# A change to a kernel

A Trainium2 kernel in Tile. Each change is traced through the code before it is run; then its result is given, and at the end why.

## The inputs

From the reference program:

~~~python
D_MODEL = 2048
BATCH = 1
SEQ = 256
DEPTH = 2
HEAD_DIM = 128
ROT_DIM = HEAD_DIM // 4
ROPE_THETA = 500000.0
NORM_EPS = 1e-6
D_FF = 4 * D_MODEL
D_PLE = 256
N_A_LAYERS = DEPTH // 2
N_B_LAYERS = DEPTH - N_A_LAYERS
QBLOCK = 128
NEG_INF = -1e30
FORCE_SCORE = 1e9
TINY = 1e-20
DILATED_GROUPS = ((128, 1), (512, 4), (2048, 16))
HEADS_PER_GROUP_A = D_MODEL // (2 * HEAD_DIM)
NSA_HEADS = D_MODEL // HEAD_DIM
NSA_KV_GROUPS = 4
CMP_LEN = 32
CMP_STRIDE = 16
CMP_HIDDEN = 2 * HEAD_DIM
SLC_LEN = 64
SLC_TOP_N = 16
WIN_LEN = 512
N_NSA_BRANCH = 3
kernel_name = "yoco_dilated_nsa_hybrid"
_drawn_inputs = setup_inputs
def setup_inputs(seed: int = 0) -> dict:
    key = jax.random.key(seed)
    ks = jax.random.split(key, 24)
    f32 = jnp.float32
    def nrm(k, shape, fan_in, scale=1.0):
        return jax.random.normal(k, shape, f32) * (scale * fan_in ** -0.5)
    def gain(k, shape):
        return 1.0 + 0.02 * jax.random.normal(k, shape, f32)
    GA = len(DILATED_GROUPS)
    a_in_cols = 3 * GA * HEADS_PER_GROUP_A * HEAD_DIM
    a_out_rows = HEADS_PER_GROUP_A * HEAD_DIM
    b_q_cols = NSA_HEADS * HEAD_DIM + N_NSA_BRANCH * NSA_HEADS
    kv_cols = 6 * NSA_KV_GROUPS * HEAD_DIM
    return {
        "x": jax.random.normal(ks[0], (BATCH, SEQ, D_MODEL), f32),
        "p": jax.random.normal(ks[1], (DEPTH, BATCH, SEQ, D_PLE), f32),
        "a_w_in": nrm(ks[2], (N_A_LAYERS, D_MODEL, a_in_cols), D_MODEL),
        "a_w_out": nrm(ks[3], (N_A_LAYERS, a_out_rows, D_MODEL), a_out_rows),
        "b_w_qg": nrm(ks[4], (N_B_LAYERS, D_MODEL, b_q_cols), D_MODEL),
        "b_w_out": nrm(ks[5], (N_B_LAYERS, NSA_HEADS * HEAD_DIM, D_MODEL), NSA_HEADS * HEAD_DIM),
        "kv_norm_g": gain(ks[6], (D_MODEL,)),
        "w_kv_shared": nrm(ks[7], (D_MODEL, kv_cols), D_MODEL),
        "cmp_pe_k": 0.1 * jax.random.normal(ks[8], (CMP_LEN, HEAD_DIM), f32),
        "cmp_w1_k": nrm(ks[9], (CMP_LEN * HEAD_DIM, CMP_HIDDEN), CMP_LEN * HEAD_DIM),
        "cmp_w2_k": nrm(ks[10], (CMP_HIDDEN, HEAD_DIM), CMP_HIDDEN, 2.0),
        "cmp_pe_v": 0.1 * jax.random.normal(ks[11], (CMP_LEN, HEAD_DIM), f32),
        "cmp_w1_v": nrm(ks[12], (CMP_LEN * HEAD_DIM, CMP_HIDDEN), CMP_LEN * HEAD_DIM),
        "cmp_w2_v": nrm(ks[13], (CMP_HIDDEN, HEAD_DIM), CMP_HIDDEN, 2.0),
        "attn_norm_g": gain(ks[14], (DEPTH, D_MODEL)),
        "mlp_norm_g": gain(ks[15], (DEPTH, D_MODEL)),
        "mlp_w1": nrm(ks[16], (DEPTH, D_MODEL, D_FF), D_MODEL),
        "mlp_w2": nrm(ks[17], (DEPTH, D_FF, D_MODEL), D_FF, 0.5),
        "ple_norm_g": gain(ks[18], (DEPTH, D_MODEL)),
        "ple_w_gate": nrm(ks[19], (DEPTH, D_MODEL, D_MODEL), D_MODEL),
        "ple_w_proj": nrm(ks[20], (DEPTH, D_PLE, D_MODEL), D_PLE, 0.5),
        "final_norm_g": gain(ks[21], (D_MODEL,)),
    }
def setup_inputs(seed=0):
    import zlib
    import numpy as np
    out = dict(_drawn_inputs(seed))
    spreads = {}
    factors = {'kv_norm_g': 6.148,
     'cmp_pe_k': 4.098,
     'attn_norm_g': 6.448,
     'mlp_norm_g': 3.634,
     'ple_norm_g': 64.0,
     'final_norm_g': 7.596,
     'cmp_pe_v': 8.0}
    for name, (base, spread) in spreads.items():
        noise = np.random.default_rng([zlib.crc32(name.encode()), seed]).standard_normal(out[name].shape)
        drawn = base * np.exp(spread * noise) if base else spread * noise
        out[name] = __import__('jax').numpy.asarray(drawn.astype(out[name].dtype))
    for name, factor in factors.items():
        out[name] = (out[name] * factor).astype(out[name].dtype)
    return out
~~~

## The kernel

This version passes the check below. Parts that the changes do not touch are left out, as marked.

~~~python
import math
from contextlib import ExitStack
import numpy as np
import concourse.bass as bass
import concourse.tile as tile
from concourse import mybir
from concourse._compat import with_exitstack
F32 = mybir.dt.float32
F32R = mybir.dt.float32r
AF = mybir.ActivationFunctionType
ALU = mybir.AluOpType
P = 128
D = 2048
T = 256
KT = D // P
DH = 128
EPS = 1e-6
SCALE = DH ** -0.5
NEG = -1e30
TINY = 1e-20
HA = 8
NGA = 3
HB = 16
GB = 4
NFB = 4
CH = 1024
ROPE_SWAP = [(j + 16) % 32 for j in range(32)]
DMA_AHEAD = 7
SPLIT_AHEAD = 3
RAW_BUFS, HI_BUFS, LO_BUFS = 4, 6, 5
G_ATTN, G_MLP, G_PLE, G_KV, G_FIN = 0, 2, 4, 6, 7
def f32(ap):
    return ap.bitcast(F32)
class Program:
    def __init__(self):
        self.steps, self.active, self.waiting, self.after = [], [], [], []
    def op(self, fn):
        self.steps.append((None, fn))
    def chunk(self, src, fn):
        self.steps.append((src, fn))
    def collect(self, fn):
        kept, self.steps = self.steps, []
        fn()
        got, self.steps = self.steps, kept
        return got
    def advance(self):
        started, self.waiting = self.waiting, []
        going = []
        for g in self.active + started:
            try:
                (self.after if next(g) == "tensor" else going).append(g)
            except StopIteration:
                pass
        self.active = going
    def finish_tensor(self):
        after, self.after = self.after, []
        for g in after:
            self.begin(g)
    def until(self, cond):
        for _ in range(100):
            if cond():
                return
            self.advance()
            self.finish_tensor()
        raise RuntimeError("a step waits for what no earlier step makes")
    def begin(self, g):
        try:
            next(g)
            self.active.append(g)
        except StopIteration:
            pass
    def run(self, load, copy, sub):
        srcs = [s for s, _ in self.steps if s is not None]
        raw, hi, lo = {}, {}, {}
        loaded = at = copied = subbed = 0
        for src, fn in self.steps:
            if src is None:
                g = fn()
                if g is not None:
                    self.begin(g)
                continue
# ... lines 82 to 90 left out
            while copied < loaded and copied <= at + ahead + (ahead > 0):
                hi[copied] = copy(copied, raw[copied])
                copied += 1
            while subbed < copied and subbed <= at + ahead:
                lo[subbed] = sub(subbed, raw.pop(subbed), hi[subbed])
                subbed += 1
            if not starting:
                self.advance()
            self.waiting += fn(hi.pop(at), lo.pop(at)) or []
            self.finish_tensor()
            at += 1
        self.until(lambda: not self.active and not self.waiting)
@with_exitstack
def kernel_body(ctx: ExitStack, tc: tile.TileContext, a: dict, out: bass.AP):
# ... lines 105 to 107 left out
    const = ctx.enter_context(tc.tile_pool(name="const", bufs=1))
    xpool = ctx.enter_context(tc.tile_pool(name="x", bufs=1))
    stat = ctx.enter_context(tc.tile_pool(name="stat", bufs=2))
    tmp = ctx.enter_context(tc.tile_pool(name="tmp", bufs=2))
    xap = ctx.enter_context(tc.tile_pool(name="xa", bufs=KT))
    wpool = ctx.enter_context(tc.tile_pool(name="w", bufs=4))
    pspool = ctx.enter_context(tc.tile_pool(name="ps", bufs=1, space=bass.MemoryType.PSUM))
    cur = {}
    def open_pool(key):
        es = ExitStack()
        cur[key] = es.enter_context(tc.tile_pool(name=key, reuse_waits="tile", bufs=1))
        cur[key + "/es"] = es
    def close_pool(key):
        cur.pop(key)
        cur.pop(key + "/es").close()
    def bank():
        return pspool.tile([P, 512], F32, tag="mm", name="mm", bufs=4)
    def banks2():
        return pspool.tile([P, 2, 512], F32, tag="at", name="at", bufs=2)
    gains = const.tile([P, 8, KT], F32, name="gains")
    nc.scalar.dma_start(gains, a["gains"])
    xp = [xpool.tile([P, 2 * T], F32, name=f"x{j}") for j in range(KT // 2)]
    x = [xp[k // 2][:, k % 2 * T:(k % 2 + 1) * T] for k in range(KT)]
    ones = const.tile([P, P], F32, name="ones")
    nc.vector.memset(ones, 1.0)
    ident = const.tile([P, P], F32, name="ident")
    ropeC = const.tile([32, T], F32, name="ropeC")
    ropeS = const.tile([32, T], F32, name="ropeS")
    pair = const.tile([P, 64], F32, name="pair")
    warm = const.tile([P, 1], F32, name="warm")
    nc.scalar.copy(warm, ones[:, :1])
    def load_x(j, half=None):
        c = slice(0, 2 * T) if half is None else slice(half * T, (half + 1) * T)
        nc.sync.dma_start(xp[j][:, c], a["xT"][:, j * 2 * T:(j + 1) * 2 * T][:, c])
    def load(n, src):
        t = wpool.tile([P, CH], F32, tag="raw", name="raw", bufs=RAW_BUFS)
        for c in pieces(n):
            nc.sync.dma_start(t[:, c], src[:, c])
        if n < KT // 2 - 1:
            load_x(n + 1)
        return t
    def pieces(n):
        return [slice(0, CH // 2), slice(CH // 2, CH)] if n == 0 else [slice(0, CH)]
    def copy(n, t):
        hi = wpool.tile([P, CH], F32R, tag="hi", name="whi", bufs=HI_BUFS)
        for c in pieces(n):
            nc.scalar.copy(hi[:, c], t[:, c])
        return hi
    def sub(n, t, hi):
        lo = wpool.tile([P, CH], F32R, tag="lo", name="wlo", bufs=LO_BUFS)
        for c in pieces(n):
            nc.vector.tensor_sub(lo[:, c], t[:, c], f32(hi)[:, c])
        return lo
    class Norm:
        def __init__(self):
            self.acc, self.n, self.done, self.r = None, 0, 0, None
        def square(self, k, eng=None):
            s = stat.tile([P, T], F32, tag="acc", name="acc") if self.n == 0 else \
                tmp.tile([P, T], F32, tag="sq", name="sq", bufs=3)
            if self.n == 0:
                self.acc = s
            if eng is None:
                nc.scalar.activation(s, x[k], AF.Square)
            else:
                eng.tensor_mul(s, x[k], x[k])
            self.n += 1
            return s
        def add(self, s, eng=None):
            if s is not self.acc:
                (eng or nc.vector).tensor_add(self.acc, self.acc, s)
            self.done += 1
        def column(self, parts):
            ps = banks2()[:, 0, :] if parity[0] else bank()
            for j in range(2):
                for i, p in enumerate(parts):
                    nc.tensor.matmul(ps[:, j:j + 1], p[:, j * P:(j + 1) * P], ones[:, :1],
                                     start=i == 0, stop=i == len(parts) - 1)
            return ps
        def root(self, ps):
            self.v, self.z = (stat.tile([P, 2], F32, tag=n, name=n) for n in ("sv", "sz"))
            nc.vector.tensor_scalar(self.v, ps[:, :2], 1.0 / D, EPS, op0=ALU.mult, op1=ALU.add)
            nc.scalar.activation(self.z, self.v, AF.Sqrt)
        def invert(self):
            v, z = self.v, self.z
            y, r = (stat.tile([P, 2], F32, tag=n, name=n) for n in ("sy", "col"))
            nc.vector.reciprocal(y, z)
            nc.vector.tensor_mul(z, y, y)
            nc.vector.scalar_tensor_tensor(z, z, -0.5, v, op0=ALU.mult, op1=ALU.mult)
            nc.vector.scalar_tensor_tensor(r, z, 1.5, y, op0=ALU.add, op1=ALU.mult)
            self.diag = stat.tile([P, T], F32, tag="diag", name="diag", bufs=1)
            for j in range(2):
                nc.vector.tensor_scalar_mul(self.diag[:, j * P:(j + 1) * P], ident, r[:, j:j + 1])
            self.col = r
        def spread(self, ps):
            nc.tensor.matmul(ps[:, 128:128 + T], ones, self.diag, start=True, stop=True)
            return ps[:, 128:128 + T]
        def factor(self, roped=False):
            while self.done < KT:
                yield
            yield "tensor"
# ... lines 208 to 215 left out
            r = stat.tile([P, T], F32, tag="sr", name="sr", bufs=1)
            nc.scalar.copy(r, rp)
            if roped:
                yield
                self.rc = stat.tile([P, T], F32, tag="rc", name="rc", bufs=1)
                self.rs = stat.tile([32, T], F32, tag="rs", name="rs", bufs=1)
# ... lines 222 to 226 left out
        def rb(self):
            return self.r
    def split_hi(k, gi):
        t = xap.tile([P, 2 * T], F32R, tag="xa", name="xa")
        nc.scalar.activation(t[:, :T], x[k], AF.Identity, scale=gains[:, gi, k:k + 1])
        return t
    def split_lo(t, k, gi):
        nc.vector.scalar_tensor_tensor(t[:, T:], x[k], gains[:, gi, k:k + 1], f32(t[:, :T]),
                                       op0=ALU.mult, op1=ALU.subtract)
    def split_x(k, gi, to):
        t = split_hi(k, gi)
        yield
        split_lo(t, k, gi)
        to[k] = t
    def renorm(k, gi, to, norm):
        t = split_hi(k, gi)
        s = norm.square(k)
        yield
        split_lo(t, k, gi)
        to[k] = t
        norm.add(s)
    def have(acts, k):
        prog.until(lambda: acts[k] is not None)
        return acts[k]
    def mm_tile(ps, hi, lo, col, rhs, first, last):
        nc.tensor.matmul(ps, hi[:, col:col + P], rhs, start=first, stop=False)
        nc.tensor.matmul(ps[:, :T], lo[:, col:col + P], rhs[:, :T], start=False, stop=last)
    def sum_halves(ps):
        s = tmp.tile([P, T], F32, tag="es", name="es", bufs=4)
        nc.scalar.copy(s, ps[:, :T])
        t = tmp.tile([P, T], F32, tag="et", name="et", bufs=7)
        nc.vector.tensor_add(t, ps[:, T:], s)
        return t
    parity = [0]
    def four_banks():
        parity[0] ^= 1
        if parity[0]:
            return [bank() for _ in range(4)]
        return [p[:, i, :] for p in (banks2(), banks2()) for i in range(2)]
    def delayed(g, n):
        for _ in range(n):
            yield
        yield from g
    def quad(src, nk, acts, done, hooks=None, single_ring=False, late=False):
        st = []
        for c in range(nk // 2):
            def step(hi, lo, c=c):
                if c == 0:
                    st.extend([bank() for _ in range(4)] if single_ring else four_banks())
                for i in range(2):
                    have(acts, 2 * c + i)
                for f in range(4):
                    for i in range(2):
                        k = 2 * c + i
                        mm_tile(st[f], hi, lo, i * 512 + f * P, acts[k], k == 0, k == nk - 1)
                if c < nk // 2 - 1:
                    return []
                return [delayed(done(f, st[f]), f // 2 if late else 0) for f in range(4)]
            prog.chunk(src(c), step)
            for fn in (hooks or {}).get(c, ()):
                prog.op(fn)
    def single(src, acts, done, mid=(), ring=bank, one_half=False):
        st = []
        for c in range(2):
            def step(hi, lo, c=c):
                if c == 0:
                    st.append(ring())
                for i in range(8):
                    k = 8 * c + i
                    if one_half:
                        xg, ps = have(acts, k), st[0][:, :T]
                        wh, wl = hi[:, i * P:(i + 1) * P], lo[:, i * P:(i + 1) * P]
                        nc.tensor.matmul(ps, wh, xg[:, :T], start=k == 0, stop=False)
                        nc.tensor.matmul(ps, wh, xg[:, T:], start=False, stop=False)
                        nc.tensor.matmul(ps, wl, xg[:, :T], start=False, stop=k == KT - 1)
                        continue
                    mm_tile(st[0], hi, lo, i * P, have(acts, k), k == 0, k == KT - 1)
                return [done(st[0])] if c else []
            prog.chunk(src(c), step)
            if c == 0:
                for fn in mid:
                    prog.op(fn)
    def token_major(src, acts, done, hooks=None, ring=bank):
        st = []
        for c in range(KT // 2):
            def step(hi, lo, c=c):
                if c == 0:
                    if ring is bank:
                        st.extend([bank(), bank()])
                    else:
                        b = banks2()
                        st.extend([b[:, 0, :], b[:, 1, :]])
                for i in range(2):
                    k = 2 * c + i
                    xg = have(acts, k)
                    wh, wl = hi[:, i * 512:(i + 1) * 512], lo[:, i * 512:(i + 1) * 512]
                    for j in range(2):
                        xh, xl = xg[:, j * P:(j + 1) * P], xg[:, T + j * P:T + (j + 1) * P]
                        nc.tensor.matmul(st[j], xh, wh, start=k == 0, stop=False)
                        nc.tensor.matmul(st[j], xl, wh, start=False, stop=False)
                        nc.tensor.matmul(st[j], xh, wl, start=False, stop=k == KT - 1)
                return [done(j, st[j]) for j in range(2)] if c == KT // 2 - 1 else []
            prog.chunk(src(c), step)
            for fn in (hooks or {}).get(c, ()):
                prog.op(fn)
    def to_head(ps, norm, dst, roped, mark, late=0):
        t = sum_halves(ps)
        for _ in range(1 + late):
            yield
        while norm.r is None:
            yield
        if callable(dst):
            dst = dst()
        if not roped:
            nc.vector.tensor_mul(dst, t, norm.rb)
        else:
            sh = tmp.tile([32, T], F32, tag="rsh", name="rsh", bufs=2)
            nc.vector.stream_shuffle(sh, t[:32, :], ROPE_SWAP)
            nc.vector.tensor_mul(dst, t, norm.rc)
            nc.vector.tensor_mul(sh, sh, norm.rs)
            nc.vector.tensor_add(dst[:32, :], dst[:32, :], sh)
        mark()
    def split_to(dst, src):
        nc.scalar.copy(dst[:, :T], src)
        yield
        nc.vector.tensor_sub(dst[:, T:], src, f32(dst[:, :T]))
    def add_to_x(k, ps):
        nc.vector.tensor_add(x[k], ps[:, :T], x[k])
        nc.vector.tensor_add(x[k], ps[:, T:], x[k])
    def new_x():
        return [None] * KT
    def out_proj(src, nk, oT, gi, to, norm, hooks, single_ring):
        for q in range(4):
            def done(f, ps, q=q):
                add_to_x(4 * q + f, ps)
                yield
                yield from renorm(4 * q + f, gi, to, norm)
            quad(lambda c, q=q: src[q * (nk // 2) + c], nk, oT, done, hooks if q == 0 else None,
                 single_ring and q == 0, True)
            if q == 0 and single_ring:
                prog.op(lambda: parity.__setitem__(0, 1))
    def mlp(layer, xg, norm, to, norm2):
        for b in range(NFB):
            h = [None] * 16
            for q in range(4):
                def done(f, ps, q=q, h=h):
                    t = sum_halves(ps)
                    yield
                    while norm.r is None:
                        yield
                    nc.vector.scalar_tensor_tensor(t, t, 0.0, norm.rb, op0=ALU.max, op1=ALU.mult)
                    yield
                    nc.scalar.activation(t, t, AF.Square)
                    ht = cur["h"].tile([P, 2 * T], F32R, tag="h", name="h", bufs=20)
                    yield from split_to(ht, t)
                    h[4 * q + f] = ht
                base = layer * 128 + (b * 4 + q) * 8
                quad(lambda c, base=base: a["w1"][base + c], KT, xg, done,
                     {4: [norm.factor]} if b == 0 and q == 0 else None, late=True)
            for q in range(4):
                def done(f, ps, q=q, b=b):
                    k = 4 * q + f
                    add_to_x(k, ps)
                    if b == NFB - 1:
                        yield
                        yield from renorm(k, G_PLE + layer, to, norm2)
                base = layer * 128 + (b * 4 + q) * 8
                quad(lambda c, base=base: a["w2"][base + c], 16, h, done, late=True)
    def load_p(layer, to):
        for k in range(2):
            s = cur["h"].tile([P, T], F32, tag="ps", name="ps", bufs=2)
            nc.gpsimd.dma_start(s, a["pT"][layer][:, k * T:(k + 1) * T])
            t = cur["h"].tile([P, 2 * T], F32R, tag="pg", name="pg", bufs=2)
            yield
            yield from split_to(t, s)
            to[k] = t
    def ple(layer, pg, xg, norm, nxt, norm2, last):
        pj = [None] * KT
        def last_gate(ps):
            k = KT - 1
            prog.until(lambda: norm2.done == k)
            t = tmp.tile([P, T], F32, tag="et", name="et", bufs=7)
            nc.vector.tensor_mul(t, ps[:, :T], norm.rb)
            nc.scalar.activation(t, t, AF.Sigmoid)
            nc.scalar.activation(warm, ones[:, :1], AF.Sqrt)
            nc.vector.tensor_mul(t, t, pj[k])
            nc.vector.tensor_add(x[k], x[k], t)
            s = norm2.square(k, nc.vector)
            col = norm2.column([norm2.acc, s])
            norm2.root(col)
            nc.scalar.activation(x[k], x[k], AF.Identity, scale=gains[:, G_FIN, k:k + 1])
            norm2.invert()
            r = norm2.spread(col)
            for i, (k0, n) in enumerate([(0, 1), (1, 1)] + [(2 * j, 2) for j in range(1, KT // 2)]):
                y = xp[k0 // 2][:, k0 % 2 * T:(k0 % 2 + n) * T]
                y3 = y.rearrange("p (n t) -> p n t", t=T)
                nc.vector.tensor_mul(y3, y3, r[:, None, :].to_broadcast([P, n, T]))
                (nc.sync, nc.scalar)[i % 2].dma_start(out[:, k0 * T:(k0 + n) * T], y)
            return
            yield
        def gate_done(k, ps):
            t = sum_halves(ps)
            for _ in range(k % 4 // 2):
                yield
            while norm.r is None:
                yield
            nc.vector.tensor_mul(t, t, norm.rb)
            yield
            nc.scalar.activation(t, t, AF.Sigmoid)
            yield
            nc.vector.tensor_mul(t, t, pj[k])
            nc.vector.tensor_add(x[k], x[k], t)
            yield
            if last or k < 12:
                s = norm2.square(k)
                if last:
                    nc.scalar.activation(x[k], x[k], AF.Identity, scale=gains[:, G_FIN, k:k + 1])
                yield
                norm2.add(s)
            else:
                yield from renorm(k, G_KV, nxt, norm2)
        for q in range(4):
            def proj_done(f, ps, q=q):
                s = tmp.tile([P, T], F32, tag="es", name="es", bufs=4)
                nc.scalar.copy(s, ps[:, :T])
                t = cur["h"].tile([P, T], F32, tag="pj", name="pj", bufs=8)
                nc.vector.tensor_add(t, ps[:, T:], s)
                pj[4 * q + f] = t
                return
                yield
            quad(lambda c, q=q: a["w_proj"][layer * 4 + q], 2, pg, proj_done)
            hooks = {4: [norm.factor]} if q == 0 else {}
            if q == 3 and not last:
                for c in range(6):
                    hooks[c] = [lambda k=k: split_x(k, G_KV, nxt) for k in (2 * c, 2 * c + 1)]
            if q == 3 and last:
                for f in range(4):
                    single(lambda c, f=f: a["w_gl"][2 * f + c], xg,
                           (lambda ps, k=12 + f: gate_done(k, ps)) if f < 3 else last_gate,
                           ring=lambda: banks2()[:, 0, :], one_half=f == 3)
            else:
                quad(lambda c, q=q: a["w_gate"][layer * 32 + q * 8 + c], KT, xg,
                     lambda f, ps, q=q: gate_done(4 * q + f, ps), hooks)
    n_a0, n_m0, n_p0, n_b1, n_m1, n_p1, n_fin = (Norm() for _ in range(7))
    x_a0, x_m0, x_p0, x_kv, x_a1, x_m1, x_p1 = (new_x() for _ in range(7))
    def start0():
        load_x(0, 0)
        load_x(0, 1)
        open_pool("A")
        pa = cur["A"]
        cur["mA0"] = pa.tile([P, NGA * P], F32, name="mA0")
        cur["mA1"] = pa.tile([P, NGA * T], F32, name="mA1")
    def tables():
        nc.sync.dma_start(ident, a["ident"])
        nc.sync.dma_start(ropeC, a["ropeC"])
        nc.sync.dma_start(ropeS, a["ropeS"])
        nc.sync.dma_start(cur["mA0"], a["mA0"])
        nc.sync.dma_start(cur["mA1"], a["mA1"])
    prog.op(start0)
    def start_x(k):
        return split_x(k, G_ATTN, x_a0)
    prog.op(lambda: start_x(0))
    prog.op(lambda: start_x(1))
    def square_pair(j):
        pa = cur["A"]
        if j == 0:
            cur["sum2"] = pa.tile([P, NGA * (P + T)], F32, name="p", tag="p")[:, :2 * T]
        total = cur["sum2"]
        s = pa.tile([P, 2 * T], F32, tag="v1", name="v1", bufs=3) if j else total
        nc.scalar.activation(s, xp[j], AF.Square)
        yield
        if j:
            nc.vector.tensor_add(total, total, s)
        if j == KT // 2 - 1:
            n_a0.acc = stat.tile([P, T], F32, tag="acc", name="acc")
            nc.vector.tensor_add(n_a0.acc, total[:, :T], total[:, T:])
            n_a0.done = KT
    qk, va, ready = {}, {}, {}
    oT = [None] * HA
    def qk_done(h, i, ps):
        if i == 0:
            qk[h] = cur["A"].tile([P, 6 * T], F32, tag="qk", name="qk", bufs=2)
            ready[h] = 0
        def mark():
            ready[h] += 1
        yield from to_head(ps, n_a0, qk[h][:, i * T:(i + 1) * T], True, mark)
    def v_done(u, j, ps):
        while n_a0.r is None:
            yield
        v = cur["A"].tile([P, 512], F32, tag="v1", name="v1", bufs=3) if j else \
            cur["A"].tile([P, 2, 512], F32R, tag="v0", name="v0", bufs=3)
        col = n_a0.col[:, j:j + 1]
        nc.scalar.activation(v if j else v[:, 0], ps, AF.Identity, scale=col)
        if not j:
            yield
            nc.vector.scalar_tensor_tensor(v[:, 1], ps, col, f32(v[:, 0]), op0=ALU.mult, op1=ALU.subtract)
        va[u, j] = v
    sm = {}
    def a_scores(h):
        prog.until(lambda: ready.get(h) == 6)
        sb = banks2()
        flat, s0 = sb.rearrange("p a b -> p (a b)"), bank()
        for g in range(NGA):
            q, k = qk[h][:, g * T:(g + 1) * T], qk[h][:, (3 + g) * T:(4 + g) * T]
            nc.tensor.matmul(s0[:, g * P:(g + 1) * P], q[:, :P], k[:, :P], start=True, stop=True)
            nc.tensor.matmul(flat[:, g * T:(g + 1) * T], q[:, P:], k, start=True, stop=True)
        yield
        pa = cur["A"]
        p = pa.tile([P, NGA * (P + T)], F32, tag="p", name="p")
        s4 = pa.tile([P, 4], F32, tag="s4", name="s4", bufs=2)
        lo, parts = 0, []
        for j, (src, mask) in enumerate(((s0, cur["mA0"]), (flat, cur["mA1"]))):
            w = mask.shape[1]
            parts.append(p[:, lo:lo + w])
            nc.vector.tensor_tensor_reduce(out=parts[j], in0=src[:, :w], in1=mask, scale=-SCALE, scalar=3e38,
                                           op0=ALU.add, op1=ALU.min, accum_out=s4[:, j:j + 1])
            lo += w
        yield
        for j, d in enumerate(parts):
            nc.scalar.activation(d, d, AF.Exp, bias=s4[:, j:j + 1], scale=-1.0, accum_out=s4[:, 2 + j:3 + j])
        yield
        nc.vector.reciprocal(s4[:, 2:4], s4[:, 2:4])
        for j, d in enumerate(parts):
            nc.vector.tensor_scalar_mul(d, d, s4[:, 2 + j:3 + j])
        sm[h] = p
    def a_transpose(h):
        prog.until(lambda: h in sm)
        p = sm.pop(h)
        sb = banks2()
        flat, t0 = sb.rearrange("p a b -> p (a b)"), bank()
        w = NGA * P
        for g in range(NGA):
            nc.tensor.transpose(flat[:, g * T:g * T + P], p[:, g * P:(g + 1) * P], ident)
            nc.tensor.transpose(flat[:, g * T + P:(g + 1) * T], p[:, w + g * T:w + g * T + P], ident)
        for g in range(NGA):
            nc.tensor.transpose(t0[:, g * P:(g + 1) * P], p[:, w + g * T + P:w + (g + 1) * T], ident)
        yield
        pt = cur["A"].tile([P, NGA, 2, T], F32R, tag="pt", name="pt", bufs=2)
        pl = cur["A"].tile([P, w], F32, tag="pl", name="pl", bufs=2)
        early = flat[:, :NGA * T].rearrange("p (g t) -> p g t", g=NGA)
        nc.scalar.copy(pt[:, :, 0, :], early)
        nc.scalar.copy(pl, t0[:, :w])
        yield
        nc.vector.tensor_sub(pt[:, :, 1, :], early, f32(pt[:, :, 0, :]))
        sm[h, "T"] = pt, pl
    def a_pv(h, wide=False):
        units = {divmod(3 * h + g, 4)[0] for g in range(NGA)}
        prog.until(lambda: (h, "T") in sm and all((u, j) in va for u in units for j in range(2)))
        pt, pl = sm.pop((h, "T"))
        pv = (banks2()[:, 0, :] if wide else bank())[:, :T]
        for g in range(NGA):
            u, c = divmod(3 * h + g, 4)
            c = slice(c * P, (c + 1) * P)
            if g:
                nc.tensor.matmul(pv[:, P:], va[u, 1][:, c], pl[:, g * P:(g + 1) * P], start=False, stop=False)
            for vp, pp in ((0, 0), (0, 1), (1, 0)):
                nc.tensor.matmul(pv, va[u, 0][:, vp, c], pt[:, g, pp, :], start=g == vp == pp == 0,
                                 stop=g == NGA - 1 and vp == 1)
            if g == 0:
                nc.tensor.matmul(pv[:, P:], va[u, 1][:, c], pl[:, :P], start=False, stop=False)
        yield
        o = cur["A"].tile([P, 2 * T], F32R, tag="oT", name="oT", bufs=HA)
        yield from split_to(o, pv)
        oT[h] = o
    def v_unit(u, hooks=None, ring=bank):
        token_major(lambda c: a["w_v"][u * 8 + c], x_a0, lambda j, ps: v_done(u, j, ps), hooks, ring)
    hooks = {c: [lambda k=k: start_x(k) for k in (2 * c + 2, 2 * c + 3)] for c in range(7)}
    hooks[4].append(tables)
    v_unit(0, hooks, banks2)
    prog.op(lambda: nc.vector.tensor_add(pair, ident[:, :64], ident[:, 64:]) and None)
    for h in range(HA):
        for i in range(6):
            single(lambda c, h=h, i=i: a["w_qk"][(h * 6 + i) * 2 + c], x_a0,
                   lambda ps, h=h, i=i: qk_done(h, i, ps),
                   [lambda h=h: a_scores(h - 1)] if h and i == 1 else
                   [lambda h=h: a_transpose(h - 1)] if h and i == 3 else
                   [lambda i=i: square_pair(2 * i)] if not h and i < 4 else ())
            if not h and i < 4:
                prog.op(lambda i=i: square_pair(2 * i + 1))
            if not h and i == 3:
                prog.op(lambda: n_a0.factor(True))
            if 0 < h < HA - 1 and i == 4:
                prog.op(lambda h=h: a_pv(h - 1))
# ... lines 610 to 615 left out
    out_proj(a["w_oA"], HA, oT, G_MLP, x_m0, n_m0,
             {0: [lambda: a_pv(HA - 2, True)], 1: [lambda: a_pv(HA - 1, True)]}, True)
    prog.op(lambda: close_pool("A"))
    prog.op(lambda: open_pool("h"))
    p0, p1 = [None] * 2, [None] * 2
    prog.op(lambda: load_p(0, p0))
    mlp(0, x_m0, n_m0, x_p0, n_p0)
    ple(0, p0, x_p0, n_p0, x_kv, n_b1, False)
    kvt, zt = {}, {}
    def start1():
        while x_kv[KT - 1] is None or n_b1.r is None:
            yield
        close_pool("h")
# ... lines 629 to 634 left out
        kvt["vc"] = pb.tile([P, GB * DH], F32R, name="vc")
        nc.gpsimd.memset(f32(kvt["vc"]), 0.0)
        kvt["m0"] = pb.tile([P, P], F32, name="m0")
        kvt["m1"] = pb.tile([P, T], F32, name="m1")
        kvt["mc"] = pb.tile([P, 2, 2, 16], F32, name="mc")
# ... lines 640 to 642 left out
        kvt["gs"] = pb.tile([P, 2, 64], F32, name="gs")
        for j in range(2):
            kvt["pc", j] = pb.tile([P, P], F32R, name=f"pc{j}")
            kvt["pcT", j] = pb.tile([P, T], F32R, name=f"pcT{j}")
            for n in ("pc", "pcT"):
                nc.gpsimd.memset(f32(kvt[n, j]), 0.0)
        for n in ("w2_k", "w2_v"):
            zt[n] = pb.tile([P, 2, DH], F32, name=n)
            nc.gpsimd.dma_start(zt[n], a[n])
        for n in ("rcC", "rcS"):
            zt[n] = pb.tile([64, 32], F32, name=n)
# ... lines 654 to 656 left out
        for n in ("rk", "rv"):
            zt[n] = pc.tile([P, GB * T], F32, name=n)
        for j in range(2):
            zt["z", j] = pc.tile([P, 8, 2, GB, 16], F32R, name=f"z{j}")
            nc.gpsimd.memset(f32(zt["z", j]), 0.0)
        for n in ("pe_k", "pe_v"):
            zt[n] = pc.tile([P, 32], F32, name=n)
            nc.gpsimd.dma_start(zt[n], a[n])
    KW = 16 + 2 * T
    def k_or_o():
        return cur["O"].tile([P, 2 * KW], F32R, tag="ko", name="ko", bufs=HB // 2)
    def kt(g, part):
        return kvt["k", g][:, part * KW:(part + 1) * KW]
    def kt_blocks(g, part, i):
        return kt(g, part)[:, 16:].rearrange("p (j n t) -> p j n t", j=2, n=2)[:, :, i, :]
    def raw_quad(n, i, hooks=None):
        def done(f, ps):
            def mark():
                ready[n] = ready.get(n, 0) + 1
            yield from to_head(ps, n_b1, lambda: zt[n][:, f * T:(f + 1) * T], False, mark, f)
        quad(lambda c: a["w_kv"][i * 8 + c], KT, x_kv, done, hooks)
    def key_quad(n, i, which, hooks=None):
        def done(f, ps):
            t = tmp.tile([P, T], F32, tag="et", name="et", bufs=7)
            yield from to_head(ps, n_b1, t, True, lambda: None, 2 * f)
            t2 = t.rearrange("p (j t) -> p j t", j=2)
            yield
            nc.scalar.copy(kt_blocks(f, 0, which), t2)
            yield
            nc.vector.tensor_sub(kt_blocks(f, 1, which), t2, f32(kt_blocks(f, 0, which)))
            ready[n] = ready.get(n, 0) + 1
        quad(lambda c: a["w_kv"][i * 8 + c], KT, x_kv, done, hooks)
    def value_unit(n, i, hooks=None):
        def done(j, ps):
            col = n_b1.col[:, j:j + 1]
            if (n, 0) not in kvt:
                value_tiles(n, cur["S"])
            if j:
                nc.scalar.activation(kvt[n, 1], ps, AF.Identity, scale=col)
            else:
                v = kvt[n, 0]
                nc.scalar.activation(v[:, 0], ps, AF.Identity, scale=col)
                yield
                nc.vector.scalar_tensor_tensor(v[:, 1], ps, col, f32(v[:, 0]), op0=ALU.mult, op1=ALU.subtract)
            ready[n, j] = True
        token_major(lambda c: a["w_kv"][i * 8 + c], x_kv, done, hooks, banks2)
    def z_group(n, b):
        prog.until(lambda: ready.get("r" + n) == GB)
        raw, pe, z = zt["r" + n], zt["pe_" + n], zt["z", b % 2]
        zf = cur["C"].tile([P, GB, 15, 8], F32, tag="zf", name="zf", bufs=2)
# ... lines 707 to 713 left out
        for g in range(GB):
            nc.scalar.copy(h4[:, g], zf[:, g])
        yield
        for g in range(GB):
            nc.vector.tensor_sub(l4[:, g], zf[:, g], f32(h4[:, g]))
        ready["z", n, b] = True
    def compress(n, ring, then):
        st = []
        for c in range(8):
            def step(hi, lo, c=c):
                b = c // 2
                prog.until(lambda: ("z", n, b) in ready)
                z = zt["z", b % 2]
                if c == 0:
                    st.append(ring()[:, :256])
                for i in range(4):
                    zl = z[:, 4 * (c % 2) + i].rearrange("p a g n -> p (a g n)")
                    cols = slice(i * 256, (i + 1) * 256)
                    nc.tensor.matmul(st[0], zl, hi[:, cols], start=c == 0 and i == 0, stop=False)
                    nc.tensor.matmul(st[0], zl, lo[:, cols], start=False, stop=c == 7 and i == 3)
                return [gelu(n, st[0])] if c == 7 else []
            prog.chunk(a["w_c1"][(0 if n == "k" else 8) + c], step)
            if c % 2 == 1:
# ... lines 737 to 739 left out
    def gelu(n, ps):
        s = tmp.tile([P, T], F32, tag="et", name="et", bufs=7)
        nc.scalar.copy(s, ps)
        yield
        yield "tensor"
        y = bank()[:64, :256]
        nc.tensor.matmul(y, pair, s, start=True, stop=True)
        yield
        t = tmp.tile([64, T], F32, tag="et", name="et", bufs=7)
        u = tmp.tile([64, T], F32, tag="et", name="et", bufs=7)
# ... lines 750 to 758 left out
        yield "tensor"
        ps = bank()
        for k in range(2):
            nc.tensor.transpose(ps[:, k * 64:(k + 1) * 64], u[:, k * P:(k + 1) * P], ident[:64, :64])
        yield
        if n == "k":
            uT = cur["B"].tile([P, P], F32, name="uT", tag="uT", bufs=1)
            nc.scalar.copy(uT, ps[:, :P])
        else:
            uT = cur["B"].tile([P, 8, 3, 16], F32, name="uT3")
            nc.scalar.copy(uT, ps[:, :P].rearrange("p (b n) -> p b n", n=16)[:, :, None, :]
                           .to_broadcast([P, 8, 3, 16]))
        yield
        yield "tensor"
        yield from (comp_k(uT) if n == "k" else comp_v(uT))
    def comp_k(uT):
        ps = bank()
        for k in range(2):
            nc.tensor.matmul(ps[:64, :DH], uT[:, k * 64:(k + 1) * 64], zt["w2_k"][:, k, :],
                             start=k == 0, stop=k == 1)
        yield
        kc = cur["B"].tile([64, DH], F32, name="kc")
        nc.scalar.mul(kc, ps[:64, :DH], 0.5)
        yield
        w = cur["B"].tile([64, 32], F32, name="kcr")
# ... lines 784 to 788 left out
        yield "tensor"
        ps = bank()
        nc.tensor.transpose(ps[:, :64], kc, ident[:64, :64])
        yield
        for g in range(GB):
            nc.scalar.copy(kt(g, 0)[:, :16], ps[:, 16 * g:16 * g + 16])
        yield
        for g in range(GB):
            nc.vector.tensor_sub(kt(g, 1)[:, :16], ps[:, 16 * g:16 * g + 16], f32(kt(g, 0)[:, :16]))
        ready["kc"] = True
    def comp_v(uT):
        ps = bank()
        for g in range(GB):
            for k in range(2):
                nc.tensor.matmul(ps[:48, g * DH:(g + 1) * DH], uT[:, 4 * k + g].rearrange("p a n -> p (a n)"),
                                 zt["w2_v"][:, k, :], start=k == 0, stop=k == 1)
        yield
        v = kvt["vc"]
        nc.scalar.mul(v[:48], ps[:48, :], 0.5)
        yield
        nc.vector.scalar_tensor_tensor(v[32:48], ps[32:48, :], 0.5, f32(v[32:48]), op0=ALU.mult, op1=ALU.subtract)
        ready["vc"] = True
    def zipped(one, two):
        for i in range(max(len(one), len(two))):
            prog.steps += one[i] if i < len(one) else []
            prog.steps += two[i] if i < len(two) else []
    def by_chunk(steps):
        out = []
        for s in steps:
            if s[0] is not None:
                out.append([])
            out[-1].append(s)
        return out
    def both(f, g):
        zipped(by_chunk(prog.collect(f)), by_chunk(prog.collect(g)))
    key_quad("ks", 2, 0, {4: [lambda: n_b1.factor(True)], 7: [start1]})
    key_quad("kw", 4, 1)
    raw_quad("rk", 0)
    raw_quad("rv", 1, {5: [lambda: z_group("k", 0)], 6: [lambda: z_group("k", 1)]})
    both(lambda: compress("k", bank, "v"), lambda: value_unit("vs", 3))
    both(lambda: compress("v", bank, None),
         lambda: value_unit("vw", 5, {c: [lambda k=k: split_x(k, G_ATTN + 1, x_a1) for k in (2 * c, 2 * c + 1)]
                                      for c in range(8)}))
    def value_tiles(n, pool):
        kvt[n, 0] = pool.tile([P, 2, GB * DH], F32R, name=n + "0")
        kvt[n, 1] = pool.tile([P, GB * DH], F32, name=n + "1")
    def start_heads():
        close_pool("C")
        open_pool("S")
    prog.op(start_heads)
    def pt_tile():
        return cur["S"].tile([P, 6 * T], F32R, tag="pt", name="pt", bufs=1)
    def q_tile():
        return cur["S"].tile([P, 2 * T], F32R, tag="qT", name="qT", bufs=1)
    def gates(hi, lo):
        def go():
            hi3, lo3 = (f32(t).rearrange("p (k c) -> p k c", c=64) for t in (hi, lo))
            w = []
            for t in (pt_tile(), q_tile()):
                t4 = t.rearrange("p (k a c) -> p k a c", a=2, c=64)
                k0 = len(w)
                w += [t[:, k * P:(k + 1) * P] for k in range(t4.shape[1])]
                nc.scalar.copy(t4[:, :, 0, :], hi3[:, k0:len(w)])
                nc.vector.tensor_copy(t4[:, :, 1, :], lo3[:, k0:len(w)])
            yield
            yield "tensor"
            ps = bank()
            for k in range(KT):
                nc.tensor.matmul(ps, w[k], have(x_a1, k),
# ... lines 858 to 861 left out
            yield "tensor"
            ps = bank()
            for j in range(2):
                nc.tensor.matmul(ps[:, j * 64:(j + 1) * 64], t[:, j * P:(j + 1) * P], pair, start=True, stop=True)
            yield
            for j in range(2):
# ... lines 868 to 870 left out
            for j in range(2):
                g = kvt["gs"][:, j, :HB]
                nc.vector.tensor_scalar_mul(g, g, kvt["mc"][:, 1, j, 0:1])
            ready["gs"] = True
        return [go()]
    prog.chunk(a["w_g"], gates)
    qT = {}
    def q_done(h, ps):
        t = sum_halves(ps)
        sh = tmp.tile([32, T], F32, tag="rsh", name="rsh", bufs=2)
        nc.vector.stream_shuffle(sh, t[:32, :], ROPE_SWAP)
        nc.vector.tensor_mul(t, t, n_b1.rc)
        nc.vector.tensor_mul(sh, sh, n_b1.rs)
        nc.vector.tensor_add(t[:32, :], t[:32, :], sh)
        yield
        d = q_tile()
        nc.scalar.copy(d[:, :T], t)
        nc.vector.tensor_sub(d[:, T:], t, f32(d[:, :T]))
        qT[h] = d
    def b_scores(h, ring=bank):
        prog.until(lambda: h in qT and "kc" in ready)
        g = h // 4
        q = qT.pop(h)
        first = ring()
        if ring is not bank:
            first = first[:, 0, :]
        sc = banks2().rearrange("p a b -> p (a b)")
        n0 = 16 + T
        lo0 = 512 - n0
        for qp, kp, go, end in ((0, 0, True, False), (1, 0, False, False), (0, 1, False, True)):
            q0, q1 = (q[:, qp * T + j * P:qp * T + (j + 1) * P] for j in range(2))
            nc.tensor.matmul(first[:, :n0], q0, kt(g, kp)[:, :n0], start=go, stop=end)
# ... lines 903 to 905 left out
        ps = cur["S"]
        p = ps.tile([P, 3 * T], F32, tag="p", name="p", bufs=2)
        nm = ps.tile([P, 6], F32, tag="nm", name="nm", bufs=3)
        sums = ps.tile([P, 3, 2], F32, tag="sums", name="sums", bufs=3)
        ce = ps.tile([P, 32], F32, tag="ce", name="ce", bufs=3)
        pc = kvt["pc", h % 2].rearrange("p (j a n) -> p j a n", j=2, n=16)
        two = lambda t: t.rearrange("p (j t) -> p j t", j=2)
        late = sc[:, lo0 + 16:lo0 + 16 + 2 * T].rearrange("p (j n t) -> p j n t", j=2, n=2)
# ... lines 914 to 919 left out
        for i, dst, src, mask in parts:
# ... lines 921 to 924 left out
        for i, dst, src, mask in parts:
# ... lines 926 to 942 left out
    def b_transpose(h):
# ... lines 944 to 946 left out
        tr = banks2().rearrange("p a b -> p (a b)")
        for i, src in enumerate((p[:, :P], p[:, T:T + P], p[:, P:T], p[:, 2 * T:2 * T + P],
                                 p[:, T + P:2 * T], p[:, 2 * T + P:], f32(pc))):
# ... lines 950 to 952 left out
        pl = cur["S"].tile([P, T], F32, tag="pl", name="pl", bufs=1)
# ... lines 954 to 962 left out
    pairs = {}
    def b_pv(h, wide=False):
        prog.until(lambda: ("bT", h) in sm and "vc" in ready)
        g = h // 4
# ... lines 967 to 987 left out
    hooks = {0: [lambda: b_pv(HB - 4, True), lambda: b_transpose(HB - 3)],
             1: [lambda: b_scores(HB - 1, banks2)],
             2: [lambda: b_pv(HB - 3, True), lambda: b_transpose(HB - 2)],
             4: [lambda: b_pv(HB - 2, True), lambda: b_transpose(HB - 1)],
             5: [lambda: b_pv(HB - 1, True)]}
# ... lines 993 to 1001 left out
def _quads(w):
    k, n = w.shape
    return w.reshape(k // 256, 2, P, n // 512, 512).transpose(3, 0, 2, 1, 4).reshape(-1, P, CH)
def _singles(w):
    n = w.shape[1] // P
    return w.reshape(2, 8, P, n, P).transpose(3, 0, 2, 1, 4).reshape(-1, P, CH)
def _feature_major(v):
    k = v.shape[1]
    return v.T.reshape(k // P, P, -1).transpose(1, 0, 2).reshape(P, -1)
def _tables():
# ... lines 1012 to 1014 left out
    def cs(pos):
        ang = pos.astype(f)[:, None] * inv[None, :]
        c, s = np.cos(ang).astype(f), np.sin(ang).astype(f)
        return np.concatenate([c, c], 1), np.concatenate([-s, s], 1)
# ... lines 1019 to 1021 left out
    c, s = cs(np.tile(cmp_pos, GB))
# ... lines 1023 to 1032 left out
    both = np.stack([np.where(vc, 0.0, NEG), vc]).astype(f)
# ... lines 1034 to 1063 left out
def kernel(**inputs):
# ... lines 1065 to 1071 left out
    args = {n: nc.dram_tensor(f"in_{n}", v.shape, _mybir.dt.from_np(v.dtype), kind="ExternalInput").ap()
            for n, v in laid.items()}
    out = nc.dram_tensor("out_0", (P, KT * T), F32, kind="ExternalOutput").ap()
# ... lines 1075 to 1080 left out
~~~

## The check

Each version is built for the chip and then run in the instruction-level simulator with its race detector on. The run must end, and the outputs must be finite and agree with the reference within bounds. A version can fail by a data race, a semaphore race, a deadlock, NaN or inf, wrong values, a read of memory that it has not written, or a refusal by the build. The simulator fills memory that was never written with NaN and refuses most reads of bytes that still belong to an earlier tile. Tile gives a tile its slot at its first write; tiles of one tag take their slots in the order in which the code first writes them, while other ready work may be reordered; a deadlock over slots is found when the kernel is built. The race detector takes semaphore waits and drains, with what follows from them, as order. Queue order serves between TensorE's matmuls and transposes, except in the row-tile case below; on another engine it does not order a compute instruction's write after an earlier compute instruction's read, whatever the distance. It also counts as data races, when nothing orders them, two engines on one PSUM bank and 32-partition quadrant, reads included; two matmuls from different row tiles of one tiling mode into one bank and quadrant; and two Pool instructions in which different Q7 cores both read or both write the same 16 partitions, the cores being counted from each operand's start partition. A wait on an engine's compute instruction covers its earlier compute instructions. Most reads of SBUF or PSUM bytes last written under another tensor's name are refused, padding included.

## Change 1, to the kernel above

~~~diff
--- before.py
+++ after.py
@@ -306,16 +306,22 @@
             if c == 0:
                 for fn in mid:
                     prog.op(fn)
-    def token_major(src, acts, done, hooks=None, ring=bank):
+    def two_banks(mm):
+        if mm:
+            return [bank(), bank()]
+        b = banks2()
+        return [b[:, 0, :], b[:, 1, :]]
+    def token_major(src, acts, done, hooks=None, ring=bank, whole=False):
         st = []
         for c in range(KT // 2):
             def step(hi, lo, c=c):
                 if c == 0:
-                    if ring is bank:
-                        st.extend([bank(), bank()])
+                    if whole:
+                        parity[0] ^= 1
+                        st.extend([parity[0], two_banks(parity[0])])
+                        st[:] = st[1] + st[:1]
                     else:
-                        b = banks2()
-                        st.extend([b[:, 0, :], b[:, 1, :]])
+                        st.extend(two_banks(ring is bank))
                 for i in range(2):
                     k = 2 * c + i
                     xg = have(acts, k)
@@ -325,7 +331,9 @@
                         nc.tensor.matmul(st[j], xh, wh, start=k == 0, stop=False)
                         nc.tensor.matmul(st[j], xl, wh, start=False, stop=False)
                         nc.tensor.matmul(st[j], xh, wl, start=False, stop=k == KT - 1)
-                return [done(j, st[j]) for j in range(2)] if c == KT // 2 - 1 else []
+                if c < KT // 2 - 1:
+                    return []
+                return [done(*st)] if whole else [done(j, st[j]) for j in range(2)]
             prog.chunk(src(c), step)
             for fn in (hooks or {}).get(c, ()):
                 prog.op(fn)
@@ -366,6 +374,37 @@
             if q == 0 and single_ring:
                 prog.op(lambda: parity.__setitem__(0, 1))
     def mlp(layer, xg, norm, to, norm2):
+        def down(b, q, ps0, ps1, mm):
+            c = slice(q * 512, (q + 1) * 512)
+            if b == q == 0:
+                cur["y"] = cur["h"].tile([P, 2, D], F32, name=f"y{layer}")
+            y = cur["y"]
+            for j, ps in enumerate((ps0, ps1)):
+                if b:
+                    nc.vector.tensor_add(y[:, j, c], ps, y[:, j, c])
+                else:
+                    nc.scalar.copy(y[:, j, c], ps)
+            if b < NFB - 1:
+                return
+            yield
+            yield "tensor"
+            tr = two_banks(not mm)
+            for f in range(4):
+                for j in range(2):
+                    k = 4 * q + f
+                    nc.tensor.transpose(tr[f // 2][:, (f % 2 * 2 + j) * P:(f % 2 * 2 + j + 1) * P],
+                                        y[:, j, k * P:(k + 1) * P], ident)
+            yield
+            for i in range(2):
+                nc.vector.tensor_add(xp[2 * q + i], tr[i], xp[2 * q + i])
+            for i in range(2):
+                yield
+                both = [renorm(4 * q + 2 * i + f, G_PLE + layer, to, norm2) for f in range(2)]
+                for g in both:
+                    next(g)
+                yield
+                for g in both:
+                    next(g, None)
         for b in range(NFB):
             h = [None] * 16
             for q in range(4):
@@ -384,14 +423,9 @@
                 quad(lambda c, base=base: a["w1"][base + c], KT, xg, done,
                      {4: [norm.factor]} if b == 0 and q == 0 else None, late=True)
             for q in range(4):
-                def done(f, ps, q=q, b=b):
-                    k = 4 * q + f
-                    add_to_x(k, ps)
-                    if b == NFB - 1:
-                        yield
-                        yield from renorm(k, G_PLE + layer, to, norm2)
                 base = layer * 128 + (b * 4 + q) * 8
-                quad(lambda c, base=base: a["w2"][base + c], 16, h, done, late=True)
+                token_major(lambda c, base=base: a["w2"][base + c], h,
+                            lambda ps0, ps1, mm, b=b, q=q: down(b, q, ps0, ps1, mm), whole=True)
     def load_p(layer, to):
         for k in range(2):
             s = cur["h"].tile([P, T], F32, tag="ps", name="ps", bufs=2)
~~~

### Trace

1. Hunks in order.
 - `two_banks(mm)`: two `mm` slots (1 bank each) or one `at` slot (2 banks).
 - `token_major`: new `whole` flag. It flips `parity[0]` and stores `[b0, b1, parity]` in `st`. The non-whole path goes through `two_banks(ring is bank)`.
 - Return value: one `done(*st)` when `whole`, otherwise the former two generators.
 - `down`: new tile `y0`/`y1` [128, 2, 2048] F32 in pool `h`, ACT copy or DVE add from PSUM, 8 transposes into the opposite ring, adds into `xp`, then `renorm` in pairs.
 - The w2 loop: `quad` with `add_to_x` becomes `token_major(..., whole=True)`.

2. `st` by hand. With parity 1 after the flip, `st.extend([1, [A, B]])` gives `[1, [A, B]]`. `st[:] = st[1] + st[:1]` gives `[A, B, 1]`. `done(*st)` reaches the lambda as `ps0, ps1, mm`. Matmuls index only `st[0]` and `st[1]`. The attention callers pass `banks2` or `bank`, so `ring is bank` picks the same tiles as before.

3. Do the w2 chunks have the layout that `token_major` expects? The old quad took `hi[:, i * 512 + f * P ...]` with k = 2c+i. The new one takes `hi[:, i * 512:(i + 1) * 512]` for the same k, with the same base and 8 chunks. `h[k]` holds hi in `[:T]` and lo in `[T:]`; `xh` and `xl` slice tokens j*128 from each. The products are hi·hi, lo·hi and hi·lo, the three that `mm_tile` and the half sum gave. Output is [128 tokens, 512] F32, exactly one bank. k=0 starts with `xh, wh`; k=15 stops on the last product. Each bank holds a single group.

4. Is `y` written before it is read? At b=0, q=0..3, `nc.scalar.copy(y[:, j, c], ps)` writes columns 0-511, 512-1023, 1024-1535 and 1536-2047 for both j, so the whole tile. At b=1 `nc.vector.tensor_add(y[:, j, c], ps, y[:, j, c])` reads bytes written under that name. One input is PSUM and one SBUF, which VectorE allows; outputs are 4-byte. `cur["y"]` is set by the first `down` of each layer, while `cur["h"]` is open because the w1 `done` has already used it.

5. Space. `y` is 2*2048*4 = 16384 bytes. Pool `h` held 20*2048 + 2*1024 + 2*2048 + 8*1024 = 40960+2048+4096+8192 = 55296; now 71680. The permanent pools: const 512*3+1024*2+256+32 = 3872; x 16384; stat 2048+4*64+4*1024 = 6400; tmp 3072+4096+7168+2048 = 16384; xa 32768; w 16384+24576+20480 = 61440. These sum to 137248. The total is 208928, against about 208 KiB usable by the Trainium skill's SBUF page. Unseen lines of `factor` could add some stat bytes, so a second comparison helps. Pool `A` printed: 1536+3072+4608+6144+12288+12288+64+12288+3072+16384 = 71744. That is 64 bytes more than the new `h`, beside the same permanent pools, and it fits in the passing code. Layer 0 therefore fits. For layer 1 the lines that reopen `h` are left out; the verdict does not rest on them.

6. PSUM rings within one b. Let parity be p before w1. The w1 quads use rings p^1, p, p^1, p; the w2 units use p^1, p, p^1, p. The flip count is what four quads made, so later `parity` tests see unchanged values. `late=True` reads w1 q3's f=2,3 banks (ring p) one step late, at w2 q0 c=1. The first new claim on ring p is w2 q1, seven steps later. An accumulator of unit q is read in the advance before the matmuls of the next unit's c=0, and the next claim on its ring comes later still.

7. The transposes at b=3. Step numbers after unit q ends:
 - t0 adds into `y`.
 - t1 yields "tensor" and `finish_tensor` emits the transposes after that step's matmuls.
 - t2 adds into `xp`.
 - t3 and t4 handle the first pair, t5 and t6 the second.
For mm=1, unit q+1 holds one `at` slot and `tr` takes the other `at` slot. Unit q-1's `at` accumulator was read at unit q's c=0. For mm=0, unit q+1 holds two of four `mm` slots and `tr` takes two. No claimant waits for a reader coded after it.

8. Question: does unit q=3 collide with the single-step projection quads? At t0, proj q0 takes all of ring p^1. At t1, the advance runs `proj_done`, which reads those four banks, then proj q1 takes ring p: w2 q3's accumulators there were read at t0. Then `finish_tensor` allocates `tr` in ring p^1, whose proj q0 readers are already coded. At t2, the advance emits both `nc.vector.tensor_add(xp[2 * q + i], tr[i], ...)` before proj q2 claims ring p^1. That advance closes the suspected slot cycle.

9. Transpose indices. For q=1, f=3, j=1: k=7, source `y[:, 1, 896:1024]`, destination `tr[1][:, 384:512]`. `xp[3]` holds x[6] in columns 0-255 and x[7] in 256-511; token half 1 of x[7] is 384-511. It matches. For f=0, j=0: x[4] columns 0-127 in `tr[0]`, going to `xp[2]`. Also right. Source, `ident` and destination are all F32, as in `a_transpose`. Four transposes share a bank on disjoint columns, and none accumulates later, so cleared bits cost nothing.

10. Does a reader need `x` updated earlier? Only the b=3 `renorm` in this function reads it, and both `xp` adds are coded ahead of it. x gets the full sum once instead of eight pieces, a rounding difference only.

11. Paired `renorm`. Both generators run `split_hi` and `square`, then both run `split_lo` and `add`. At most two `sq` tiles are live against three buffers, and q's chain ends at t6, before q+1 starts its own. New `xa` tiles replace those of `xg`, whose last reads were w1 at b=3. `to[k]` is complete for all 16 at t6 = gate q0 c=2, while k=14,15 are needed at c=7 and `norm.factor` starts after c=4. Both are early enough; `factor` also waits on `self.done < KT`.

12. PSUM neighbours. ACT copies `ps0`, `ps1` at b=0 and DVE reads them otherwise, after the accumulating matmuls by data dependence. DVE reading `tr[0]` while TensorE writes `tr[1]` is two banks. Other units occupy other slots. The removed `add_to_x` carried no wait that anything else used.

13. Reuse of `A`'s bytes by `y`: all b=0 writes to `y` are ACT copies and the DVE adds depend on them. The last readers are the TensorE transposes, and `start1` closes `h` after `x_kv` is done, which lies well behind them.

14. Weighing. No fault was found in layout, slots, order or operands. The riskiest new access is the `tr` allocation in the ring that the projection quads also take whole; it is closed by `self.advance()` running ahead of each step, so the `xp` adds are coded first. What remains open is layer 1's space, which the left-out lines decide. The forecast is that the check passes.

Verdict before the run: it passes the check (chance of passing: 88 in 100).

### Result

The version passed the check. It also gave the right result on a Trainium2 chip.

## Why change 1 passed

A near version deadlocked:

~~~text
DeadlockException: Deadlock detected!
Tile at_10636 (needed by I-10637, InstMatmult from kernel.py::395) is waiting for a slot of tag 'at' (without tag= or offset=, a tile's tag is its name) of pool 'ps' (bufs=2); all of that tag's slots are held by at_10618, at_10619.
Tile raw_10699 (needed by I-10700, InstDMACopy from kernel.py::145) is waiting for a slot of tag 'raw' (without tag= or offset=, a tile's tag is its name) of pool 'w' (bufs=4); all of that tag's slots are held by raw_10568, raw_10596, raw_10645, raw_10669.
If the tiles on a line above must be live at the same time, raise bufs= for their tag or give some of them another tag.
[cut]
~~~

From that version to this one:

~~~diff
--- before.py
+++ after.py
@@ -389,5 +389,5 @@
             yield
             yield "tensor"
-            tr = two_banks(mm)
+            tr = two_banks(not mm)
             for f in range(4):
                 for j in range(2):
~~~

The riskiest moment is the end of layer 0's last w2 unit. Parity is 0 after `out_proj`, so unit q=3 accumulates in `at` with `mm` 0. One step later projection quad 0 takes all four `mm` banks. The step after that, gate quad 0 takes both `at` slots and keeps them for its eight chunks, and `finish_tensor` then codes the transposes.

`tr = two_banks(not mm)` puts them in `mm`. The `proj_done` reads of those banks were coded by the same step's `advance`, so two slots come free without help from the gate.

With `two_banks(mm)` they ask for an `at` slot. The gate releases one only after chunk 7, whose matmuls need `acts[12]` to `acts[15]` by then. `renorm` makes those from the `xp` sums that read `tr`: a closed cycle. The message fits. The holders are at_10618 and at_10619, the waiter is at_10636, needed by I-10637. The 16 ids between are the gate's first step: 4 `f` x 2 `i` x 2 matmuls. The waiting `raw` tile is likely a consequence. That a slot is held until its tile's readers have run comes from Tile's allocation and the message; the cycle comes from the code.

The trace in hindsight. The forecast was right. Step 8 decided it, by noting that `tr` goes to the ring "whose proj q0 readers are already coded". It missed the holder of the other ring.

Step 8 is false in "then proj q1 takes ring p": projection and gate quads alternate in one loop, so gate q0 takes it. Its "before proj q2 claims ring p^1" is also false: the next quad to claim that ring is proj q1, at t9.

Step 11 is false in "t6 = gate q0 c=2": gate q0 starts at t1, so t6 is c=5. That still precedes c=6 and c=7, where k=12 to 15 are read; k=12 and 13 are ready at t4, c=3.

The byte sums in step 5 recount correctly. The pass settles the open doubt about layer 1's space, which rested on left-out lines.

To carry over. When a change adds a PSUM tile on the path that produces a later matmul group's operands, check which group holds each ring when the tile is first written. If that group holds every slot of a ring and needs those operands before it can finish, a tile asked from that ring deadlocks: it can come from the other ring, for example, or its tag can get more `bufs`, or the tile another tag.
